# A change to a kernel

A Trainium2 kernel in raw Bass. Each change is traced through the code before it is run; then its result is given, and at the end why.

## The inputs

From the reference program:

~~~python
D_MODEL = 1024
BATCH = 1
SEQ = 512
DEPTH = 2
DEC_BATCH = 8
DEC_SEQ = 1
PAST_LEN = 256
PAGE_SIZE = 128
H_A = 4
DK_A = 128
DV_A = 128
RET_CHUNK = 128
ROPE_BASE = 10000.0
H_B = 4
DH_B = 64
DV_B = 2 * DH_B
Q_BLOCK = 128
N_BUCKETS = 32
MAX_DISTANCE = 128
H_C = 8
DH_C = 64
R_DECAY = 64
R_A = 64
R_V = 32
R_G = 160
LNX_EPS = 64e-5
W_AQ = H_A * DK_A
W_A = H_A * DV_A
W_BQK = H_B * 2 * DH_B
W_B = H_B * DV_B
W_C = H_C * DH_C
D_FF = 4 * D_MODEL
RET_COLS = 2 * W_AQ + 2 * W_A
DIFF_COLS = 2 * W_BQK + W_B
RWKV_COLS = 3 * W_C + R_DECAY + R_A + R_G
GATE_COLS = 3 * D_MODEL
IN_COLS = RET_COLS + DIFF_COLS + RWKV_COLS + GATE_COLS
EPS = 1e-6
kernel_name = 'hybrid_retention_diffattn_rwkv7_decoder_step'
~~~

The reference program's inputs, by name, type and shape:

~~~text
x_prompt: float32 [1, 512, 1024]
x_sample: float32 [8, 1, 1024]
c_prompt: float32 [1, 1024]
c_sample: float32 [8, 1024]
cache_k_diff: float32 [2, 20, 128, 4, 128]
cache_v_diff: float32 [2, 20, 128, 4, 128]
page_table: int32 [8, 2]
state_ret: float32 [2, 8, 4, 128, 128]
state_rwkv: float32 [2, 8, 8, 64, 64]
state_shift: float32 [2, 8, 1, 1824]
rel_bias: float32 [32, 4]
w_ada: float32 [2, 1024, 6144]
b_ada: float32 [2, 6144]
norm1: float32 [2, 1024]
norm2: float32 [2, 1024]
w_in: float32 [2, 1024, 8480]
qk_norm_q: float32 [2, 64]
qk_norm_k: float32 [2, 64]
lambda_q1: float32 [2, 64]
lambda_k1: float32 [2, 64]
lambda_q2: float32 [2, 64]
lambda_k2: float32 [2, 64]
subln_diff: float32 [2, 128]
mu_shift: float32 [2, 1824]
w0: float32 [2, 512]
w_decay_up: float32 [2, 64, 512]
a0: float32 [2, 512]
w_a_up: float32 [2, 64, 512]
w_g_up: float32 [2, 160, 512]
v0: float32 [1, 512]
w_v_down: float32 [1, 512, 32]
w_v_up: float32 [1, 32, 512]
k_k: float32 [2, 512]
k_a: float32 [2, 512]
r_k: float32 [2, 8, 64]
lnx_g: float32 [2, 512]
lnx_b: float32 [2, 512]
w_up_a: float32 [2, 512, 1024]
w_up_b: float32 [2, 512, 1024]
w_up_c: float32 [2, 512, 1024]
w_out: float32 [2, 1024, 1024]
w_ff1: float32 [2, 1024, 4096]
w_ff2: float32 [2, 4096, 1024]
~~~

## The kernel

This version passes the check below. Parts that the changes do not touch are left out, as marked.

~~~python
import math
from contextlib import ExitStack
import numpy as np
import concourse.bass as bass
from concourse import mybir
F32 = mybir.dt.float32
F32R = mybir.dt.float32r
I32 = mybir.dt.int32
ALU = mybir.AluOpType
ACT = mybir.ActivationFunctionType
AX = mybir.AxisListType
P = 128
D = 1024
KD = D // P
SEQ = 512
MT = SEQ // P
DEC = 8
T = SEQ + DEC
# ... lines 19 to 23 left out
HA, DA = 4, 128
HB, DB, DVB = 4, 64, 128
HC, DC = 8, 64
HP = HC // 2
# ... lines 28 to 41 left out
for _n, _w in (("ident", P), ("ones", P), ("blk", P), ("inner", HA * P), ("cross", HA * P), ("keep", 2 * P),
# ... lines 43 to 63 left out
def shape_constants():
# ... lines 65 to 72 left out
    put("ident", np.eye(P))
# ... lines 74 to 78 left out
    put("cross", np.broadcast_to(np.stack([np.exp((i + 1.0) * g) for g in log_g])[None], (P, HA, P)))
    put("tail", np.exp((P - 1.0 - i)[:, None] * log_g[None]))
    put("chunk", np.broadcast_to(np.exp(P * log_g)[None], (P, HA)))
    put("gamma", np.broadcast_to(np.exp(log_g)[None], (P, HA)))
    same = (i[:, None] // CH) == (i[None, :] // CH)
    before = same & (i[:, None] < i[None, :])
# ... lines 85 to 106 left out
    scan[0:SEQ:CH] = 0
    scan[SEQ:] = 0
    put("scan", np.broadcast_to(scan[None], (P, T)))
# ... lines 110 to 133 left out
    put("laminit", np.broadcast_to(np.array([[x, 1.0 - x] for x in li])[None], (P, DEPTH, 2)))
    put("vmix", np.broadcast_to((np.arange(DEPTH) > 0)[None], (P, DEPTH)))
# ... lines 136 to 139 left out
    def next(self, by=1):
        self.j += by
        if self.i is None:
            self.base, self.j = self.base + self.j, 0
            return self.base
        return self.i * self.per + (self.base + self.j)
# ... lines 146 to 160 left out
def build(nc, a, consts, outs):
# ... lines 162 to 165 left out
    V, S, G, PE = nc.vector, nc.scalar, nc.gpsimd, nc.tensor
    with ExitStack() as ctx:
        def sb(name, n, dt=F32, p=P):
            return ctx.enter_context(nc.sbuf_tensor(name, [p, n], dt))
        def aligned(at_byte):
            return -(-at_byte // 32) * 32
        x_at = aligned(nc.sbuf_base)
        xT = sb("xT", KD * T)[:, :].rearrange("p (k t) -> p k t", k=KD)
# ... lines 174 to 179 stand in the diff
        yT = y_raw.rearrange("p (k t) -> p k t", k=12)
        modT = sb("modT", 48 * 9)[:, :].rearrange("p (k s) -> p k s", k=48)
        coef = sb("coef", KD * 9)[:, :].rearrange("p (k s) -> p k s", k=KD)
        csT = sb("csT", KD * 9)[:, :].rearrange("p (k s) -> p k s", k=KD)
        par = sb("par", NPAR)[:, :]
        rows = sb("rows", NROW)[:, :]
        cst = sb("cst", NKEPT)[:, :]
        biasD = sb("biasD", NPG * HB)[:, :].rearrange("p (g h) -> p g h", g=NPG)
# ... lines 188 to 191 left out
        pages = sb("pages", DEC * NPG, I32, 1)[:, :]
        AR = 18688
        arena_at = aligned(nc.sbuf_base)
        arena = sb("arena", AR)[:, :]
        def halves(name, where, offset, n):
            return nc.alloc_sbuf_tensor_at(name, [P, n], F32R, offset=where + 4 * offset)[:, :]
        w_split = [[halves("w_high0", arena_at, 10240, 2048), halves("w_low0", arena_at, 12288, 2048)],
                   [halves("w_high1", arena_at, 14336, 2048), halves("w_low1", arena_at, 16384, 2048)]]
# ... lines 200 to 205 stand in the diff
        def at(base, off, *dims):
            n = 1
            for d in dims:
                n *= d
            ap = base[:, off:off + n]
            if len(dims) == 2:
                return ap.rearrange("p (a b) -> p a b", a=dims[0])
            if len(dims) == 3:
# ... lines 214 to 223 left out
        ident, ones, blk = C("ident"), C("ones"), C("blk")
# ... lines 225 to 229 left out
        sems = {n: sem(n) for n in (
            "split_high", "split_ready", "split_free", "y_split", "slot0_full", "slot1_full", "slot2_full", "slot3_full", "slot0_free", "slot1_free", "slot2_free", "slot3_free", "loaded", "loaded_act", "stored",
            "pe_for_dve", "dve_for_pe", "pe_for_act", "act_for_pe", "dve_for_act", "act_for_dve",
# ... lines 233 to 235 left out
        pe_for_dve, dve_for_pe = sems["pe_for_dve"], sems["dve_for_pe"]
        pe_for_act, act_for_pe = sems["pe_for_act"], sems["act_for_pe"]
# ... lines 238 to 249 left out
        def counts():
            c = {
                "split_high": Count(split_high), "split_ready": Count(split_ready), "split_free": Count(split_free),
                "pe_full": [Count(s) for s in slot_full], "sp_free": [Count(s) for s in slot_free],
                "dve_from_pe": Count(pe_for_dve), "pe_from_dve": Count(dve_for_pe),
                "act_from_pe": Count(pe_for_act), "pe_from_act": Count(act_for_pe),
# ... lines 256 to 264 left out
                def _(g):
                    for s in sems.values():
                        g.sem_clear(s)
        def mm(out, lhsT, rhs, start=True, stop=True):
            return PE.matmul(out, lhsT, rhs, start=start, stop=stop, skip_group_check=True)
        def tr(out, in_):
            return PE.transpose(out, in_, ident[0:in_.shape[0], 0:in_.shape[0]])
        def bc(ap, shape, *dims):
            for d in dims:
                ap = ap.unsqueeze(d)
            return ap.broadcast_to(shape)
        mult, add, sub, amax = ALU.mult, ALU.add, ALU.subtract, ALU.max
# ... lines 277 to 281 left out
            def _(v):
                c["dve"](V.memset(arena[:, 4096:6144], 0.0))
# ... lines 284 to 310 left out
        with nc.Block() as block:
            @block.scalar
            def _(s):
                c["act"](S.activation(arena[0:9, 6144:7168], arena[0:9, 5120:6144], ACT.Sigmoid))
                S.sem_inc(act_for_dve, 1)
            @block.tensor
            def _(pe):
                for k in range(KD):
                    if k >= 4:
                        pe.wait_ge(dve_for_pe, c["pe_from_dve"].next())
                    for m in range(MT):
                        tr(pb[k % 4][:, m * P:(m + 1) * P], arena[:, m * D + k * P:m * D + (k + 1) * P])
                    tr(pb[4 + k % 4][:, 0:DEC], arena[0:DEC, 4096 + k * P:4096 + (k + 1) * P]).then_inc(pe_for_dve, 1)
                pe.wait_ge(dve_for_pe, c["pe_from_dve"].next(5))
                for k in range(KD):
                    t = tr(pb[0][:, k * 9:k * 9 + 9], arena[0:9, 6144 + k * P:6144 + (k + 1) * P])
                t.then_inc(pe_for_dve, 1)
                pe.wait_ge(dve_for_pe, c["pe_from_dve"].next())
                for h in range(HB):
                    mm(pb[h], tab[0:NB + 1, h:h + 1].broadcast_to([NB + 1, P]), toe[0:NB + 1, 0:512])
                    mm(pb[4 + h][:, 0:128], tab[0:NB + 1, h:h + 1].broadcast_to([NB + 1, P]),
# ... lines 332 to 336 left out
            def _(v):
                dv = c["dve"]
                for k in range(KD):
                    v.wait_ge(pe_for_dve, c["dve_from_pe"].next())
                    V.tensor_copy(xT[:, k, 0:SEQ], pb[k % 4])
                    dv(V.tensor_copy(xT[:, k, SEQ:T], pb[4 + k % 4][:, 0:DEC]))
# ... lines 343 to 356 left out
            def _(sp):
                sp.wait_ge(dve_for_sp, c["sp_from_dve"].next())
                sp.dma_start(skew.rearrange("h p u -> p h u"), at(arena, 8192, HB, TOE)).then_inc(loaded, 16)
                sp.dma_start(v_spill, arena[:, 14000:14000 + HP * T]).then_inc(loaded, 16)
                sp.wait_ge(loaded, c["loaded"].next(32))
        clear()
        with nc.Fori(0, DEPTH) as l:
# ... lines 364 to 382 left out
            def split_hi(s, ws, n, slot, u=0, first=True, acts=None):
                if first:
                    s.wait_ge(slot_full[slot], c["pe_full"][slot].next(16))
                t = S.activation(ws[n % 2][0], ring[slot][:, u * 2048:(u + 1) * 2048], ACT.Copy)
                if acts is not None:
                    t = S.activation(acts[0], acts[2], ACT.Copy)
                t.then_inc(split_high, 1)
            def split_lo(v, ws, n, slot, u=0, last=True, acts=None):
                v.wait_ge(split_high, c["split_high"].next())
                t = V.tensor_tensor(ws[n % 2][1], ring[slot][:, u * 2048:(u + 1) * 2048], ws[n % 2][0].bitcast(F32), sub)
                if acts is not None:
                    t = V.tensor_tensor(acts[1], acts[2], acts[0].bitcast(F32), sub)
# ... lines 395 to 443 left out
                def _(pe):
                    for s in range(4):
                        pe.sem_inc(slot_free[s], 1)
            with nc.Block() as block:
                @block.tensor
                def _(pe):
                    tr(pb[0][:, 0:NPAR], arena[0:NPAR, 0:P]).then_inc(pe_for_dve, 1)
# ... lines 451 to 464 left out
                def _(s):
                    s.wait_ge(dve_for_act, c["act_from_dve"].next())
                    c["act"](S.activation(small[:, 6:8], small[:, 4:6], ACT.Exp))
                    S.sem_inc(act_for_dve, 1)
# ... lines 469 to 473 left out
            with nc.Block() as block:
# ... lines 475 to 487 left out
                def _(pe):
                    for i in range(3):
                        for s in range(5):
# ... lines 491 to 496 left out
                            if s:
                                pe.wait_ge(dve_for_pe, c["pe_from_dve"].next())
# ... lines 499 to 520 left out
            def norm_stage(gain, shift0, scale0, spill):
                with nc.Block() as block:
# ... lines 523 to 550 left out
                    def _(pe):
                        sq = at(arena, 0, KD, T)
                        for k in range(KD):
                            if k % 4 == 0:
                                pe.wait_ge(dve_for_pe, c["pe_from_dve"].next())
# ... lines 556 to 571 left out
                    if spill:
                        @block.sync
                        def _(sp):
                            sp.dma_start(x_spill, x_raw).then_inc(stored, 16)
                            sp.wait_ge(stored, c["stored"].next(16))
            norm_stage("norm1", 0, 8, True)
            def token_major(col0, n_blocks):
                with nc.Block() as block:
                    @block.sync
                    def _(sp):
                        for b in range(2, n_blocks):
                            load_w(sp, b % 2, w_in[:, col0 + 512 * b:col0 + 512 * (b + 1)])
                    @block.tensor
                    def _(pe):
                        for n in range(2 * n_blocks):
# ... lines 587 to 589 left out
                            for m in range(5):
                                if u == 0:
                                    pe.wait_ge(act_for_pe, c["pe_from_act"].next())
# ... lines 593 to 603 left out
                    def _(s):
                        S.sem_inc(act_for_pe, 5)
                        split_hi(s, w_split, 0, 0, 0)
                        split_hi(s, w_split, 1, 0, 1, first=False)
                        for b in range(n_blocks):
# ... lines 609 to 611 left out
                            for m in range(5):
# ... lines 613 to 616 left out
                                S.sem_inc(act_for_pe, 1)
# ... lines 618 to 620 left out
                    def _(v):
                        for n in range(2 * n_blocks):
                            split_lo(v, w_split, n, n // 2 % 2, n % 2, last=(n % 2 == 1))
            def heads_to_columns(block_fns, srcs, dst, heads=4, m_tiles=5):
                def pe_part(pe):
                    for n, src in enumerate(srcs):
                        pe.wait_ge(dve_for_pe, c["pe_from_dve"].next())
# ... lines 628 to 644 left out
            with nc.Block() as block:
# ... lines 646 to 650 left out
                st = at(arena, 15872, HA, P)
# ... lines 652 to 706 left out
                def _(pe):
                    pe_part(pe)
                    pe.wait_ge(dve_for_pe, c["pe_from_dve"].next())
                    for n in range(MT):
# ... lines 711 to 714 left out
                        pe.wait_ge(dve_for_pe, c["pe_from_dve"].next())
# ... lines 716 to 722 left out
                        pe.wait_ge(dve_for_pe, c["pe_from_dve"].next())
                    pe.wait_ge(dve_for_pe, c["pe_from_dve"].next())
# ... lines 725 to 729 left out
                    pe.wait_ge(dve_for_pe, c["pe_from_dve"].next())
# ... lines 731 to 735 left out
                    pe.wait_ge(dve_for_pe, c["pe_from_dve"].next())
# ... lines 737 to 740 left out
                def _(sp):
# ... lines 742 to 746 left out
                    sp.dma_start(Lo(ret_p).rearrange("o h d e -> d (o h) e"), st).then_inc(stored, 16)
# ... lines 748 to 771 left out
                def _(sp):
                    prefetch(sp, w_in[:, DIFF0:DIFF0 + 512], w_in[:, DIFF0 + 512:DIFF0 + 1024])
                @block.scalar
                def _(s):
                    c["act"](S.activation(sg, Z(3), ACT.Sigmoid))
                    act_root(s, ms, DA)
                @block.vector
                def _(v):
                    dv = c["dve"]
                    head_rms(v, dv, oa, sq, ms, 20, DA)
                    dv(V.tensor_tensor(sg, sg, Z(3), mult))
                    dv(V.tensor_tensor(oa, oa, sg, mult))
                    dve_part(v)
                @block.tensor
                def _(pe):
                    pe_part(pe)
# ... lines 788 to 791 left out
            with nc.Block() as block:
# ... lines 793 to 796 left out
                def _(v):
                    dv = c["dve"]
                    dv(V.tensor_scalar(BR("qn"), BR("qn"), DB ** -0.5, None, mult))
                    for n, (z, g) in enumerate(((zq, "qn"), (zk, "kn"))):
                        head_rms(v, dv, z, sq, ms[n], 40, DB)
                        zg = z.rearrange("p m (g d) -> p (m g) d", d=DB)
                        dv(V.tensor_tensor(zg, zg, bc(BR(g), [P, 40, DB], 1), mult))
                    V.sem_inc(dve_for_sp, 1)
                    dve_part(v)
                @block.scalar
                def _(s):
                    for n in range(2):
                        act_root(s, ms[n], DB)
                @block.tensor
                def _(pe):
                    pe_part(pe)
                @block.sync
                def _(sp):
                    sp.dma_start(biasT, bass.AP(tensor=skew.tensor, offset=P - 1,
                                                ap=[[TOE - 1, P], [P * TOE, HB], [1, SEQ]])).then_inc(loaded, 16)
                    sp.wait_ge(loaded, c["loaded"].next(16))
                    sp.wait_ge(dve_for_sp, c["sp_from_dve"].next())
                    for z, op, os in ((zk, k_p, k_s), (zv, v_p, v_s)):
                        sp.dma_start(Lo(op).rearrange("o (m p) h d -> p (o m) (h d)", p=P), z[:, 0:MT, :]).then_inc(stored, 16)
                        sp.dma_start(Lo(os).rearrange("b o h d -> b (o h d)"), z[0:DEC, MT, :]).then_inc(stored, 16)
                    sp.wait_ge(stored, c["stored"].next(64))
            ob = at(arena, 0, 5, 512)
            with nc.Block() as block:
# ... lines 825 to 833 left out
                def _(v):
                    dv = c["dve"]
                    for n in range(NU + 1):
                        if n < NU:
# ... lines 838 to 843 left out
                            for cc in range(2):
                                V.tensor_tensor(sn[:, cc, 0:kw], pb[2 * (n % 2) + cc][:, 0:kw], biasT[:, h, SEQ - kw:SEQ],
                                                add).then_inc(scores_read, 1)
# ... lines 847 to 849 left out
                        if n:
# ... lines 851 to 859 left out
                            V.scalar_tensor_tensor(aw[(n - 1) % 2][:, 0:kw], pn[:, 0, 0:kw], t8[:, 6:7], pn[:, 1, 0:kw],
                                                   mult, sub).then_inc(weights_ready, 1)
                            v.wait_ge(weights_ready, n)
                @block.scalar
                def _(s):
                    for n in range(NU + 2):
# ... lines 866 to 874 left out
                        if 1 <= n <= NU:
# ... lines 876 to 879 left out
                            S.activation(aT[(n - 1) % 2][:, 0:qb + 1, :], at(pb[4 + (n - 1) % 2], 0, MT, P)[:, 0:qb + 1, :],
                                         ACT.Copy).then_inc(turned_read, 1)
# ... lines 882 to 915 left out
            with nc.Block() as block:
# ... lines 917 to 943 left out
                def _(v):
# ... lines 945 to 947 left out
                    for b in range(DEC):
                        v.wait_ge(pe_for_dve, c["dve_from_pe"].next())
                        v.wait_ge(page_full[b % 2], 32 * (b // 2 + 1))
                        dv(V.tensor_tensor(prod, pg[b % 2], bc(pb[b % 2], [P, NPG, 512], 1), mult))
                        dv(V.tensor_reduce(scr[:, :, b, :], prod.rearrange("p g (x d) -> p g x d", d=DB), AX.X, add))
                        V.sem_inc(page_free, 1)
                        V.sem_inc(dve_for_pe, 1)
                    for g in range(NPG):
                        sg_ = scr[:, g].rearrange("p b (h c) -> p b h c", c=2)
                        dv(V.tensor_tensor(sg_, sg_, bc(biasD[:, g, :], [P, DEC, HB, 2], 1, 3), add))
                    dv(V.tensor_tensor(prod[0:DEC, 0, :], zqd[0:DEC, :], zk[0:DEC, MT, :], mult))
                    dv(V.tensor_reduce(own, prod[0:DEC, 0, :].rearrange("p (x d) -> p x d", d=DB), AX.X, add))
                    ow = own.rearrange("p (h c) -> p h c", c=2)
                    dv(V.tensor_tensor(ow, ow, bc(bias0[0:DEC], [DEC, HB, 2], 2), add))
                    dv(V.tensor_tensor(sown[0:DEC], bc(own, [DEC, DEC, 8], 1), bc(ident[0:DEC, 0:DEC], [DEC, DEC, 8], 2), mult))
# ... lines 963 to 965 left out
                    dv(V.tensor_reduce(st4[0:64, 0:1], srow[0:64], AX.X, amax))
# ... lines 967 to 972 left out
                    dv(V.tensor_tensor(comb[0:64], C("c0")[0:64], comb[0:64], sub))
# ... lines 974 to 987 left out
                def _(s):
                    s.wait_ge(dve_for_act, c["act_from_dve"].next())
                    c["act"](S.activation(srow[0:64], srow[0:64], ACT.Exp, bias=st4[0:64, 1:2],
                                          accum_out=st4[0:64, 2:3]))
                    S.sem_inc(act_for_dve, 1)
                @block.tensor
                def _(pe):
                    pe.wait_ge(dve_for_pe, c["pe_from_dve"].next())
                    for b in range(DEC):
                        if b >= 2:
                            pe.wait_ge(dve_for_pe, c["pe_from_dve"].next())
                        mm(pb[b % 2], ident[0:DEC, b:b + 1].broadcast_to([DEC, P]), zqd[0:DEC, :]).then_inc(pe_for_dve, 1)
                    pe.wait_ge(dve_for_pe, c["pe_from_dve"].next(3))
                    for g in range(NPG):
                        tr(pb[0][0:64, g * P:(g + 1) * P], scr[:, g].rearrange("p b x -> p (b x)"))
                    mm(pb[0][0:64, PAST:PAST + 1], sown[0:DEC].rearrange("p b x -> p (b x)"),
                       ones[0:DEC, 0:1]).then_inc(pe_for_dve, 1)
                    pe.wait_ge(dve_for_pe, c["pe_from_dve"].next())
# ... lines 1006 to 1008 left out
                    pe.wait_ge(dve_for_pe, c["pe_from_dve"].next())
# ... lines 1010 to 1019 left out
                    pe.wait_ge(dve_for_pe, c["pe_from_dve"].next())
                    for h in range(HB):
                        t = tr(pb[3][0:DEC, h * P:(h + 1) * P], odT[:, h * DEC:(h + 1) * DEC])
                    t.then_inc(pe_for_dve, 1)
            with nc.Block() as block:
# ... lines 1025 to 1028 left out
                def _(sp):
                    prefetch(sp, w_in[:, RW0:RW0 + 512], w_in[:, RW0 + 512:RW0 + 1024])
                @block.scalar
                def _(s):
                    act_root(s, ms, DVB)
                @block.vector
                def _(v):
                    dv = c["dve"]
                    head_rms(v, dv, ob, sq, ms, 20, DVB)
                    og = ob.rearrange("p m (g d) -> p (m g) d", d=DVB)
                    dv(V.tensor_tensor(og, og, bc(BR("subln"), [P, 20, DVB], 1), mult))
                    dve_part(v)
                @block.tensor
                def _(pe):
                    pe_part(pe)
# ... lines 1044 to 1048 left out
            r_, k_, v_ = zs[:, 0:4, :], zs[:, 4:8, :], zs[:, 8:12, :]
# ... lines 1050 to 1054 left out
            with nc.Block() as block:
                @block.sync
                def _(sp):
                    for b in range(2, 4):
                        c0 = RW0 + 512 * b
                        load_w(sp, b % 2, w_in[:, c0:min(c0 + 512, GATE0)])
                @block.tensor
                def _(pe):
                    for n in range(8):
                        fm_unit(pe, w_split, n, hT[0], hT[1], n % 2 * 4, c["pe_from_act"], pe_for_act,
                                n_tiles=4 if n < 6 else 3, first=(n % 2 == 0), last=(n % 2 == 1))
                    c["pe_from_act"].skip(4)
                @block.scalar
                def _(s):
                    S.sem_inc(act_for_pe, 4)
                    split_hi(s, w_split, 0, 0, 0)
                    split_hi(s, w_split, 1, 0, 1, first=False)
                    for b in range(4):
# ... lines 1073 to 1075 left out
                        for ct in range(4 if b < 3 else 3):
                            mc = 32 if b == 3 and ct == 2 else P
                            s.wait_ge(pe_for_act, c["act_from_pe"].next())
                            for half in range(2):
                                c["act"](S.activation(z[0:mc, 4 * b + ct, half * TH:(half + 1) * TH],
                                                      pb[4 * half + ct][0:mc, 0:TH], ACT.Copy))
                            S.sem_inc(act_for_pe, 1)
# ... lines 1083 to 1085 left out
                def _(v):
                    for n in range(8):
                        split_lo(v, w_split, n, n // 2 % 2, n % 2, last=(n % 2 == 1))
            with nc.Block() as block:
                prev_rows = arena[0:DEC, 15600:15600 + RT * P]
                prevT = at(arena, 17520, RT, DEC)
                last_rows = x_raw[0:9, 0:RT * P]
# ... lines 1093 to 1108 left out
                def _(pe):
                    pe.wait_ge(loaded, c["loaded"].base + 112)
                    for t in range(RT):
                        mc = P if t < 14 else 32
                        tr(pb[0][0:mc, t * DEC:(t + 1) * DEC], prev_rows[:, t * P:t * P + mc])
                    for t in range(RT):
                        mc = P if t < 14 else 32
                        i = tr(pb[1 + t // 4][0:9, (t % 4) * P:(t % 4) * P + mc], z[0:mc, t, SEQ - 1:T])
                    i.then_inc(pe_for_dve, 1)
                @block.vector
                def _(v):
# ... lines 1120 to 1124 left out
                    V.sem_inc(dve_for_sp, 1)
                    dv(V.tensor_copy(prevT[:, 0:14], at(pb[0], 0, 14, DEC)))
                    dv(V.tensor_copy(prevT[0:32, 14], pb[0][0:32, 14 * DEC:15 * DEC]))
                    for lo, hi, mc in ((0, 14, P), (14, 15, 32)):
                        dv(V.tensor_tensor(zs[0:mc, lo:hi, 1:SEQ], z[0:mc, lo:hi, 0:SEQ - 1], z[0:mc, lo:hi, 1:SEQ], sub))
                        dv(V.tensor_scalar(zs[0:mc, lo:hi, 0:1], z[0:mc, lo:hi, 0:1], -1.0, None, mult))
                        dv(V.tensor_tensor(zs[0:mc, lo:hi, SEQ:T], prevT[0:mc, lo:hi], z[0:mc, lo:hi, SEQ:T], sub))
                    for t in range(RT):
                        mc = P if t < 14 else 32
# ... lines 1134 to 1140 stand in the diff
            vdn = at(arena, 6240, T)
            vkeep = at(arena, 15600, HP, T)
            with nc.Block() as block:
                @block.sync
                def _(sp):
                    sp.dma_start(y3.rearrange("p k t -> p (k t)"), v_spill).then_inc(loaded, 16)
                    sp.wait_ge(dve_for_sp, c["sp_from_dve"].next())
                    sp.dma_start(v_spill, arena[:, 15600:15600 + HP * T]).then_inc(stored, 16)
                    sp.wait_ge(stored, c["stored"].next(16))
# ... lines 1150 to 1156 left out
                def _(pe):
                    pe.wait_ge(act_for_pe, c["pe_from_act"].next())
                    up(pe, w_up2, slice(0, 64), wdad).then_inc(pe_for_act, 1)
                    pe.wait_ge(act_for_pe, c["pe_from_act"].next())
                    up(pe, w_up2, slice(64, 128), wdad).then_inc(pe_for_act, 1)
                    pe.wait_ge(act_for_pe, c["pe_from_act"].next())
                    for k in range(HP):
                        for half in range(2):
                            t = mm(pb[half][0:32, 0:TH], w_vd[:, k, :], v_[:, k, half * TH:(half + 1) * TH],
                                   start=(k == 0), stop=(k == HP - 1))
                    t.then_inc(pe_for_act, 1)
                    pe.wait_ge(act_for_pe, c["pe_from_act"].next())
                    up(pe, w_vu, slice(0, 32), vdn).then_inc(pe_for_act, 1)
                    pe.wait_ge(dve_for_pe, c["pe_from_dve"].next())
# ... lines 1171 to 1174 left out
                    pe.wait_ge(dve_for_pe, c["pe_from_dve"].next())
                    for m in range(5):
                        r = P if m < MT else DEC
                        for hp in range(HP):
                            t = mm(pb[5][0:r, m * 8 + hp * 2:m * 8 + hp * 2 + 2], y3[:, hp, m * P:m * P + r], C("pair"))
                    t.then_inc(pe_for_dve, 1)
                    pe.wait_ge(dve_for_pe, c["pe_from_dve"].next())
                    for n in range(5):
                        for hp in range(HP):
                            t = tr(pb[n][0:DEC, hp * P:(hp + 1) * P], dvec[:, n, hp, :])
                    t.then_inc(pe_for_dve, 1)
                @block.scalar
                def _(s):
                    ac = c["act"]
                    ac(S.activation(wdad[0:64], wdad[0:64], ACT.Tanh))
                    S.sem_inc(act_for_pe, 1)
# ... lines 1191 to 1200 left out
                    S.sem_inc(act_for_pe, 1)
                    bias_sigmoid(z1, "a0")
                    S.sem_inc(act_for_pe, 1)
                    s.wait_ge(pe_for_act, c["act_from_pe"].next())
                    for half in range(2):
                        ac(S.activation(vdn[0:32, half * TH:(half + 1) * TH], pb[half][0:32, 0:TH], ACT.Copy))
                    S.sem_inc(act_for_pe, 1)
# ... lines 1208 to 1215 left out
                    ac(S.activation(dvec[:, 0], z0[:, :, SEQ:T], ACT.Exp))
# ... lines 1217 to 1221 left out
                    ac(S.activation(z0, y3, ACT.Exp, scale=-1.0))
# ... lines 1223 to 1225 left out
                def _(v):
# ... lines 1227 to 1232 left out
                    dv(V.tensor_tensor(y3, y3, v_, sub))
                    dv(V.scalar_tensor_tensor(vkeep, y3, vm, v_, mult, add))
                    V.sem_inc(dve_for_sp, 1)
                    dv(V.tensor_tensor(y3, y3, z2, mult))
                    dv(V.tensor_tensor(v_, v_, y3, add))
# ... lines 1238 to 1245 left out
                    for ct in range(HP):
                        ka = PR("k_a")[:, ct:ct + 1]
                        dv(V.tensor_scalar(y3[:, ct], z1[:, ct], ka, ka, mult, sub))
                    dv(V.scalar_tensor_tensor(k_, y3, 1.0, k_, add, mult))
# ... lines 1250 to 1257 left out
                    dv(V.tensor_copy(dvec[:, 1], k_[:, :, SEQ:T]))
                    dv(V.tensor_scalar(dvec[:, 2], z2[:, :, SEQ:T], -1.0, None, mult))
                    dv(V.tensor_copy(dvec[:, 3], z1[:, :, SEQ:T]))
                    dv(V.tensor_copy(dvec[:, 4], r_[:, :, SEQ:T]))
                    v.wait_ge(act_for_dve, c["dve_from_act"].next())
                    V.sem_inc(dve_for_pe, 1)
                    for ct in range(HP):
                        dv(V.tensor_tensor_scan(y3[:, ct], C("scan"), z0[:, ct], 0.0, mult, add))
                    dv(V.tensor_tensor(z0, y3, z0, sub))
                    V.sem_inc(dve_for_act, 1)
                    v.wait_ge(act_for_dve, c["dve_from_act"].next())
                    dv(V.scalar_tensor_tensor(z2, z2, -1.0, z0, mult, mult))
                    V.sem_inc(dve_for_act, 1)
                    v.wait_ge(act_for_dve, c["dve_from_act"].next())
                    dv(V.tensor_tensor(z1, z1, z0, mult))
                    dv(V.tensor_tensor(k_, k_, z0, mult))
                    dv(V.tensor_tensor(r_, r_, y3, mult))
# ... lines 1275 to 1281 stand in the diff
                t1 = at(arena, 17648, 2, HP, DC)
                u = at(small, 320, 2, HP)
                @block.sync
                def _(sp):
                    sr = L("state_rwkv").rearrange("b (q g) i j -> g i b q j", g=2)
                    so = Lo(rwkv_s).rearrange("b (q g) i j -> g i b q j", g=2)
                    for g in range(2):
                        for b in range(DEC):
                            sp.dma_start(ds_[g * 64:(g + 1) * 64, b], sr[g, :, b]).then_inc(loaded, 16)
                    sp.wait_ge(dve_for_sp, c["sp_from_dve"].next())
                    for g in range(2):
                        for b in range(DEC):
                            sp.dma_start(so[g, :, b], ds_[g * 64:(g + 1) * 64, b]).then_inc(stored, 16)
# ... lines 1295 to 1336 stand in the diff
            c["loaded"].skip(256)
            vtok = at(arena, 15600, 5, 512)
            btok = at(arena, 0, MT, 512)
            ktok = at(arena, 11960, MT, 512)
            with nc.Block() as block:
                @block.tensor
                def _(pe):
                    for n, src in enumerate((v_, z1, k_)):
                        if n:
                            pe.wait_ge(dve_for_pe, c["pe_from_dve"].next())
                        for m in range(MT):
                            for hp in range(HP):
                                t = tr(pb[m][:, hp * P:(hp + 1) * P], src[:, hp, m * P:(m + 1) * P])
                        if n == 0:
                            for hp in range(HP):
                                t = tr(pb[4][0:DEC, hp * P:(hp + 1) * P], src[:, hp, SEQ:T])
                        t.then_inc(pe_for_dve, 1)
                @block.vector
                def _(v):
                    dv = c["dve"]
                    for n, dst in enumerate((vtok, btok, ktok)):
                        v.wait_ge(pe_for_dve, c["dve_from_pe"].next())
                        for m in range(MT):
                            dv(V.tensor_copy(dst[:, m], pb[m]))
                        if n == 0:
                            dv(V.tensor_copy(dst[0:DEC, MT], pb[4][0:DEC, :]))
                        V.sem_inc(dve_for_pe, 1)
            c["pe_from_dve"].skip(1)
# ... lines 1365 to 1373 left out
                def _(v):
                    c["dve"](V.memset(stb, 0.0))
            keep = C("keep", 2, P)
            level = C("level", 6, P)
            with nc.Block() as block:
                @block.tensor
                def _(pe):
                    turn = c["pe_from_dve"]
                    for m in range(MT):
# ... lines 1383 to 1385 left out
                        if m:
                            pe.wait_ge(act_for_pe, c["pe_from_act"].next())
                        for n, (left, right) in enumerate(((z1, z2), (z1, r_), (k_, z2), (k_, r_))):
                            for g in range(2):
                                gs = slice(g * 64, (g + 1) * 64)
                                for hp in range(HP):
                                    t = mm(pb[2 * n + g][:, hp * P:(hp + 1) * P], left[gs, hp, tok], right[gs, hp, tok])
                        t.then_inc(pe_for_dve, 1)
                        for lv in range(6):
                            for g in range(2):
                                pe.wait_ge(dve_for_pe, turn.next())
                                for hp in range(HP):
                                    t = mm(pb[g][:, hp * P:(hp + 1) * P], m_ba[:, g, hp, :],
                                           ident if lv == 0 else xm[:, g, hp, :])
                                t.then_inc(pe_for_dve, 1)
                            for g in range(2):
                                pe.wait_ge(dve_for_pe, turn.next())
                                for hp in range(HP):
                                    hs = slice(hp * P, (hp + 1) * P)
                                    t = mm(pb[4 + g][:, hs], m1[:, g, hp, :], ident if lv == 0 else xt[:, g, hp, :])
                                    if 0 < lv < 5:
                                        t = mm(pb[2 + g][:, hs], xt[:, g, hp, :], m1[:, g, hp, :])
                                t.then_inc(pe_for_dve, 1)
                        for cc in range(2):
# ... lines 1410 to 1413 left out
                            for hp in range(HP):
                                mm(pb[0][r, hp * P:(hp + 1) * P], z2[:, hp, tk], stb[:, hp, :], start=(hp == 0), stop=False)
# ... lines 1416 to 1423 left out
                            for hp in range(HP):
                                hs = slice(hp * P, (hp + 1) * P)
                                mm(pb[3][:, hs], btok[r, m, hs], uu[r, hs], stop=False)
                                t = mm(pb[3][:, hs], ktok[r, m, hs], vtok[r, m, hs], start=False)
                            if cc:
                                pe.wait_ge(act_for_pe, c["pe_from_act"].next())
                            for hp in range(HP):
                                t = mm(pb[2][r, hp * P:(hp + 1) * P], r_[:, hp, tk], stb[:, hp, :], start=(hp == 0), stop=False)
# ... lines 1432 to 1437 left out
                    for hp in range(HP):
                        t = tr(pb[0][:, hp * P:(hp + 1) * P], stb[:, hp, :])
                    t.then_inc(pe_for_dve, 1)
                    c["pe_from_act"].skip(1)
                @block.vector
                def _(v):
                    dv = c["dve"]
                    done = c["dve_from_pe"]
                    for m in range(MT):
                        v.wait_ge(pe_for_dve, done.next())
                        for n, (dst, kp) in enumerate(((m_ba, 0), (m_br, 1), (m_ka, 0), (m_kr, 1))):
                            for g in range(2):
                                dv(V.tensor_tensor(dst[:, g], at(pb[2 * n + g], 0, HP, P), bc(keep[:, kp], [P, HP, P], 1), mult))
                        V.sem_inc(dve_for_pe, 2)
                        for lv in range(6):
                            for g in range(2):
                                v.wait_ge(pe_for_dve, done.next())
                                dv(V.tensor_tensor(m1[:, g], at(pb[g], 0, HP, P), bc(level[:, lv], [P, HP, P], 1), mult))
                                V.sem_inc(dve_for_pe, 1)
                            for g in range(2):
                                v.wait_ge(pe_for_dve, done.next())
                                if lv == 0:
                                    V.tensor_tensor(xm[:, g], m1[:, g], bc(ident, [P, HP, P], 1), add)
                                elif lv < 5:
                                    V.tensor_tensor(xm[:, g], xm[:, g], at(pb[2 + g], 0, HP, P), add)
                                dv(V.tensor_tensor(xt[:, g], bc(ident, [P, HP, P], 1) if lv == 0 else xt[:, g],
                                                   at(pb[4 + g], 0, HP, P), add))
                                if lv < 5:
                                    V.sem_inc(dve_for_pe, 1)
                        for cc in range(2):
# ... lines 1468 to 1477 left out
                            dv(V.tensor_tensor(upd, at(pb[3], 0, HP, P), bc(blk, [P, HP, P], 1), mult))
                            dv(V.tensor_tensor(stb, stb, upd, add))
                            dv(V.tensor_tensor(stb, stb, bc(dend[:, :, 2 * m + cc], [P, HP, P], 2), mult))
# ... lines 1481 to 1485 left out
                def _(s):
                    for n in range(2 * MT):
                        r = slice(n % 2 * 64, (n % 2 + 1) * 64)
                        s.wait_ge(pe_for_act, c["act_from_pe"].next())
                        c["act"](S.activation(ytok[r, n // 2], pb[2][r], ACT.Copy))
                        S.sem_inc(act_for_pe, 1)
                @block.sync
                def _(sp):
                    sp.wait_ge(dve_for_sp, c["sp_from_dve"].next())
                    o = Lo(rwkv_p).rearrange("o (q g) i j -> g i (o q) j", g=2)
                    for g in range(2):
                        sp.dma_start(o[g], at(arena, 7264, HP, P)[g * 64:(g + 1) * 64, :, g * 64:(g + 1) * 64]).then_inc(stored, 16)
                    sp.wait_ge(stored, c["stored"].next(32))
            with nc.Block() as block:
# ... lines 1500 to 1502 left out
                pe_part, dve_part = heads_to_columns(None, [ytok], yT[:, 8:12, :])
                @block.sync
                def _(sp):
                    load_w(sp, 0, w_in[:, GATE0:GATE0 + 512])
                @block.scalar
                def _(s):
                    s.wait_ge(dve_for_act, c["act_from_dve"].next())
                    c["act"](S.activation(ms, ms, ACT.Sqrt, bias=eps_ln, scale=1.0 / DC))
                    S.sem_inc(act_for_dve, 1)
                @block.tensor
                def _(pe):
                    for m in range(5):
                        r = P if m < MT else DEC
                        mm(pb[m][0:r], gd[:, 0, m * P:m * P + r], w_g1, stop=False)
                        t = mm(pb[m][0:r], gd[0:32, 1, m * P:m * P + r], w_g2, start=False)
                    t.then_inc(pe_for_dve, 1)
                    pe_part(pe)
                @block.vector
                def _(v):
                    dv = c["dve"]
                    yg = ytok.rearrange("p m (g d) -> p (m g) d", d=DC)
                    vg = vtok.rearrange("p m (g d) -> p (m g) d", d=DC)
                    sg_ = sq.rearrange("p m (g d) -> p (m g) d", d=DC)
                    dv(V.tensor_reduce(mu_, yg, AX.X, add))
                    dv(V.tensor_scalar(mu_, mu_, 1.0 / DC, None, mult))
                    dv(V.tensor_tensor(yg, yg, bc(mu_, [P, 40, DC], 2), sub))
                    dv(V.tensor_tensor(sq, ytok, ytok, mult))
                    dv(V.tensor_reduce(ms, sg_, AX.X, add))
# ... lines 1531 to 1533 left out
                    dv(V.tensor_tensor(yg, yg, bc(ms, [P, 40, DC], 2), mult))
# ... lines 1535 to 1547 left out
            with nc.Block() as block:
# ... lines 1549 to 1552 left out
                def _(sp):
                    for q in range(6):
                        n, og = q // 2, q % 2
                        g0 = GATE0 + n * D + og * 512
                        if q:
                            load_w(sp, 0, w_in[:, g0:g0 + 512])
                        load_w4(sp, 1, L(names[n])[:, og * 512:(og + 1) * 512])
                    prefetch(sp, L("w_out")[:, 0:512], L("w_out")[:, 512:1024])
# ... lines 1561 to 1571 left out
                def _(s):
                    split_hi(s, w_split, 0, 0, 0)
                    split_hi(s, w_split, 1, 0, 1, first=False)
                    for q in range(6):
                        s.wait_ge(split_free, c["split_free"].next())
                        split_hi(s, w_split, 3 * q + 2, 1)
                        for ct in range(4):
# ... lines 1579 to 1582 left out
                            S.sem_inc(act_for_pe, 1)
# ... lines 1584 to 1632 left out
            with nc.Block() as block:
                @block.sync
                def _(sp):
                    sp.dma_start(x_raw, x_spill).then_inc(loaded, 16)
                    w1 = L("w_ff1")
                    prefetch(sp, w1[:, 0:512], w1[:, 512:1024])
                @block.tensor
                def _(pe):
                    for n in range(4):
                        if n < 2:
                            pe.wait_ge(dve_for_pe, c["pe_from_dve"].next())
                        fm_unit(pe, w_split, n, msp[0], msp[1], n % 2 * 4, c["pe_from_dve"] if n else None, pe_for_dve,
                                first=(n % 2 == 0), last=(n % 2 == 1))
                    c["pe_from_dve"].skip(4)
# ... lines 1647 to 1678 left out
            with nc.Block() as block:
# ... lines 1680 to 1691 left out
                def _(pe):
                    for n in range(16):
                        fm_unit(pe, f_split, n, hT[0], hT[1], n % 2 * 4, c["pe_from_act"], pe_for_act,
                                first=(n % 2 == 0), last=(n % 2 == 1))
                    c["pe_from_act"].skip(4)
                @block.scalar
                def _(s):
                    S.sem_inc(act_for_pe, 4)
                    split_hi(s, f_split, 0, 0, 0)
                    split_hi(s, f_split, 1, 0, 1, first=False)
                    for b in range(8):
# ... lines 1703 to 1705 left out
                        for ct in range(4):
# ... lines 1707 to 1710 left out
                            S.sem_inc(act_for_pe, 1)
# ... lines 1712 to 1732 left out
                def _(sp):
                    w2 = L("w_ff2")
                    for og in range(2):
                        for kg in range(0 if og else 2, 4):
                            load_w(sp, kg % 2, w2[kg * 1024:(kg + 1) * 1024, og * 512:(og + 1) * 512])
                @block.tensor
                def _(pe):
                    for n in range(16):
                        fm_unit(pe, f_split, n, fsp[0], fsp[1], n % 2 * 4, c["pe_from_dve"], pe_for_dve,
                                first=(n % 8 == 0), last=(n % 8 == 7))
                    c["pe_from_dve"].skip(4)
                @block.scalar
                def _(s):
                    for n in range(16):
                        if n == 9:
                            s.wait_ge(dve_for_act, c["act_from_dve"].next())
                        elif n >= 2:
                            s.wait_ge(split_free, c["split_free"].next())
                        split_hi(s, f_split, n, n // 2 % 2, n % 2, first=(n % 2 == 0), acts=ffu(n))
                    s.wait_ge(split_free, c["split_free"].next())
# ... lines 1753 to 1768 left out
        with nc.Block() as block:
            @block.tensor
            def _(pe):
                for m in range(5):
                    if m >= 3:
                        pe.wait_ge(dve_for_pe, c["pe_from_dve"].next())
                    r = P if m < MT else DEC
                    for k in range(KD):
                        t = tr(pb[2 * (m % 3) + k // 4][0:r, (k % 4) * P:(k % 4 + 1) * P], xT[:, k, m * P:m * P + r])
                    t.then_inc(pe_for_dve, 1)
            @block.vector
            def _(v):
                for m in range(5):
                    r = P if m < MT else DEC
                    v.wait_ge(pe_for_dve, c["dve_from_pe"].next())
                    for j in range(2):
                        c["dve"](V.tensor_copy(arena[0:r, m * D + j * 512:m * D + (j + 1) * 512], pb[2 * (m % 3) + j][0:r]))
                    V.sem_inc(dve_for_pe, 1)
                    V.sem_inc(dve_for_sp, 1)
            @block.sync
            def _(sp):
                for m in range(5):
                    sp.wait_ge(dve_for_sp, c["sp_from_dve"].next())
                    if m < MT:
                        sp.dma_start(y_p[0, m * P:(m + 1) * P, :], arena[:, m * D:(m + 1) * D]).then_inc(stored, 16)
                    else:
                        sp.dma_start(y_s.rearrange("b o d -> b (o d)"), arena[0:DEC, m * D:(m + 1) * D]).then_inc(stored, 16)
                sp.wait_ge(stored, c["stored"].next(80))
# ... lines 1797 to 1822 left out
~~~

## The check

Each version is built for the chip and then run in the instruction-level simulator with its race detector on. The run must end, and the outputs must be finite and agree with the reference within bounds. A version can fail by a data race, a semaphore race, a deadlock, NaN or inf, wrong values, a read of memory that it has not written, or a refusal by the build. The simulator fills memory that was never written with NaN and refuses most reads of bytes that still belong to an earlier tile.

## Change 1, to the kernel above

~~~diff
--- before.py
+++ after.py
@@ -174,6 +174,7 @@
         x_raw = xT.rearrange("p k t -> p (k t)")
         h_raw = [sb(f"h_{n}", KD * T + P - DEC, F32R)[:, :] for n in ("high", "low")]
         hT = [h[:, 0:KD * T].rearrange("p (k t) -> p k t", k=KD) for h in h_raw]
+        ring_at = aligned(nc.sbuf_base)
         ring = [sb("ring0", 4096)[:, :], sb("ring1", 4096)[:, :], None, None]
         y_at = aligned(nc.sbuf_base)
         y_raw = sb("yT", 12 * T)[:, :]
@@ -200,6 +201,8 @@
         f_split = [[halves("f_high0", y_at, 0, 2048), halves("f_low0", y_at, 2048, 2048)],
                    [halves("f_high1", y_at, 4096, 2048), halves("f_low1", arena_at, 16640, 2048)]]
         y_split = [halves("y_high", x_at, 0, HP * T), halves("y_low", x_at, HP * T, HP * T)]
+        tok_split = [halves("tok_high", x_at, 0, 2560), halves("tok_low", ring_at, 4096 + 1536, 2560)]
+        tok_place = halves("tok_place", arena_at, 0, DEC * P).rearrange("p (b n) -> p b n", b=DEC)
         m_split = [halves("m_high", arena_at, 4160, KD * T), halves("m_low", y_at, 0, KD * T)]
         ring[2], ring[3] = arena[:, 6300:10396], arena[:, 10396:14492]
         pb = [ctx.enter_context(nc.psum_tensor(f"pb{i}", [P, 512], F32))[:, :] for i in range(8)]
@@ -1134,7 +1137,7 @@
                         dv(V.scalar_tensor_tensor(zs[0:mc, t, :], zs[0:mc, t, :], PR("mu")[0:mc, t:t + 1], z[0:mc, t, :], mult, add))
             c["loaded"].skip(112)
             dvec = at(arena, 6760, 5, HP, DEC)
-            tokv = at(x_raw, 0, 5, 512)
+            tokv = [x.rearrange("p (n c) -> p n c", n=5) for x in tok_split]
             bonus = at(small, 200, 5, HC)
             dend = at(small, 256, HP, 8)
             yd = at(small, 288, HP, DEC)
@@ -1275,7 +1278,8 @@
                     dv(V.tensor_copy(dend, y3[:, :, CH - 1:SEQ:CH]))
                     v.wait_ge(pe_for_dve, c["dve_from_pe"].next())
                     for n in range(5):
-                        dv(V.tensor_copy(tokv[0:DEC, n], pb[n][0:DEC, :]))
+                        dv(V.tensor_copy(tokv[0][0:DEC, n], pb[n][0:DEC, :]))
+                        dv(V.tensor_tensor(tokv[1][0:DEC, n], pb[n][0:DEC, :], tokv[0][0:DEC, n].bitcast(F32), sub))
             ytok = at(x_raw, 0, 5, 512)
             with nc.Block() as block:
                 ds_ = at(arena, 15600, DEC, HP, DC)
@@ -1295,42 +1299,48 @@
                     sp.wait_ge(stored, c["stored"].next(256))
                 @block.tensor
                 def _(pe):
-                    for q in range(4):
-                        if q:
+                    pe.wait_ge(act_for_pe, c["pe_from_act"].next())
+                    for b in range(DEC):
+                        if b >= 2:
                             pe.wait_ge(dve_for_pe, c["pe_from_dve"].next())
-                        for n in range(5):
-                            x = tokv[0:DEC, n, :].rearrange("b (q g j) -> b g q j", g=2, j=DC)
-                            for b2 in range(2):
-                                for g in range(2):
-                                    b = 2 * q + b2
-                                    t = mm(pb[n][g * 64:(g + 1) * 64, b2 * 256:(b2 + 1) * 256],
-                                           ident[0:DEC, b:b + 1].broadcast_to([DEC, 64]), x[:, g])
+                        for n in (2, 0, 3, 1, 4):
+                            for g in (1, 0):
+                                for x in range(2):
+                                    row = tokv[x][0:DEC, n, :].rearrange("b (q g j) -> b g q j", g=2, j=DC)
+                                    t = mm(pb[n][0:(g + 1) * 64, b % 2 * 256:(b % 2 + 1) * 256],
+                                           tok_place[0:DEC, b, (1 - g) * 64:P], row[:, g],
+                                           start=(g == 1 and x == 0), stop=(g == 0 and x == 1))
                         t.then_inc(pe_for_dve, 1)
-                    pe.wait_ge(dve_for_pe, c["pe_from_dve"].next())
+                    pe.wait_ge(dve_for_pe, c["pe_from_dve"].next(3))
                     for hp in range(HP):
                         t = tr(pb[5][0:DEC, hp * P:(hp + 1) * P], yd[:, hp, :])
                     t.then_inc(pe_for_dve, 1)
+                @block.scalar
+                def _(s):
+                    S.activation(tok_place[0:DEC, :, 0:64], bc(ident[0:DEC, 0:DEC], [DEC, DEC, 64], 2), ACT.Copy, scale=0.0)
+                    c["act"](S.activation(tok_place[0:DEC, :, 64:P], bc(ident[0:DEC, 0:DEC], [DEC, DEC, 64], 2), ACT.Copy))
+                    S.sem_inc(act_for_pe, 1)
                 @block.vector
                 def _(v):
                     dv = c["dve"]
                     v.wait_ge(loaded, c["loaded"].base + 256)
-                    for q in range(4):
-                        s2 = ds_[:, 2 * q:2 * q + 2]
-                        sf, tf = s2.rearrange("p b q j -> p (b q) j"), t1.rearrange("p b q j -> p (b q) j")
-                        w3, k3, a3, b3, r3 = (at(pb[n], 0, 8, DC) for n in range(5))
-                        uf = u.rearrange("p b q -> p (b q)")
+                    for b in range(DEC):
+                        st = ds_[:, b]
+                        w3, k3, a3, b3, r3 = (at(pb[n], b % 2 * 256, HP, DC) for n in range(5))
+                        ub = u[:, b % 2]
+                        vv = v_[:, :, SEQ + b:SEQ + b + 1].rearrange("p q o -> p (q o)")
                         v.wait_ge(pe_for_dve, c["dve_from_pe"].next())
-                        dv(V.tensor_tensor(tf, sf, a3, mult))
-                        dv(V.tensor_reduce(uf, tf, AX.X, add))
-                        dv(V.tensor_tensor(sf, sf, w3, mult))
-                        dv(V.tensor_tensor(tf, b3, bc(uf, [P, 8, DC], 2), mult))
-                        dv(V.tensor_tensor(sf, sf, tf, add))
-                        vv = v_[:, :, SEQ + 2 * q:SEQ + 2 * q + 2].rearrange("p q b -> p b q")
-                        dv(V.tensor_tensor(t1, at(pb[1], 0, 2, HP, DC), bc(vv, [P, 2, HP, DC], 3), mult))
-                        dv(V.tensor_tensor(sf, sf, tf, add))
-                        dv(V.tensor_tensor(tf, sf, r3, mult))
-                        dv(V.tensor_reduce(yd[:, :, 2 * q:2 * q + 2].rearrange("p q b -> p b q"), t1, AX.X, add))
+                        V.tensor_tensor(t1[:, 1], k3, bc(vv, [P, HP, DC], 2), mult)
+                        dv(V.tensor_tensor(t1[:, 0], st, a3, mult))
+                        V.tensor_tensor(st, st, w3, mult)
+                        dv(V.tensor_reduce(ub, t1[:, 0], AX.X, add))
+                        dv(V.tensor_tensor(t1[:, 0], b3, bc(ub, [P, HP, DC], 2), mult))
+                        dv(V.tensor_tensor(t1[:, 0], t1[:, 0], t1[:, 1], add))
+                        dv(V.tensor_tensor(st, st, t1[:, 0], add))
+                        dv(V.tensor_tensor(t1[:, 0], st, r3, mult))
                         V.sem_inc(dve_for_pe, 1)
+                        dv(V.tensor_reduce(yd[:, :, b:b + 1].rearrange("p q o -> p (q o)"), t1[:, 0], AX.X, add))
+                    V.sem_inc(dve_for_pe, 1)
                     V.sem_inc(dve_for_sp, 1)
                     v.wait_ge(pe_for_dve, c["dve_from_pe"].next())
                     dv(V.tensor_copy(ytok[0:DEC, MT], pb[5][0:DEC, :]))
~~~

### Trace

1. The hunks, in order.
- Setup: `ring_at` records the address before `ring0`. No bytes are added.
- Aliases: `tok_high` is at x_at, floats 0..2559. `tok_low` is at ring_at, floats 5632..8191. `tok_place` is at arena floats 0..1023. All three are F32R.
- `tokv` becomes a pair of [P, 5, 512] views.
- Previous block's tail: each of the five banks `pb[0..4]` is copied to high, and the remainder goes to low.
- State step, PE: four trips of two tokens become eight trips of one token. Each trip uses half of every bank, `b % 2 * 256`. The matmuls use `tok_place` and waits on `dve_for_pe` and `act_for_pe` change.
- State step, ACT: a new block fills `tok_place` and increments `act_for_pe`.
- State step, DVE: the loop works per token on `ds_`, `t1`, `u`, `yd` and `pb[0..4]`.

2. Addresses. `ring0` and `ring1` hold 4096 floats each, so floats 5632..8191 are floats 1536..4095 of `ring1` and end exactly at its end. Is anything live there? The weights of RW block b=3 were consumed by the split before that block closed. The next printed loads are `load_w(sp, 0, ...)` into slot 0, and later `load_w4(sp, 1, ...)`. The placement of `w_up2`, `w_vd`, `w_vu`, `w_g1` and `w_g2` is left out. The offset 1536 leaves the head of `ring1` alone, and no printed line puts live bytes above it.

3. `tok_high` covers the bytes of the former `tokv` at x_raw 0..2559, which were already scratch there. `ytok` is the same region: its row MT is written at floats 2048..2559 by `tensor_copy(ytok[0:DEC, MT], pb[5]...)`. Is the PE still reading tok_high n=4 then? That copy waits on the increment of the `pb[5]` transposes, which follow all token matmuls. TensorE matmuls complete in program order, so this closes.

4. `tok_place` at arena 0..1023. `btok` is later placed at arena 0 and written from `z1` without harming a live source, and `dvec` starts at 6760. `vdn` at 6240 equals 12*520, which fits z rows starting at arena 0, so the bytes belong to `z0`. Its last printed uses are the k_ and z1 products, both in the previous block. `ds_` is at 15600 and `t1` at 17648, both clear of it.

5. Filling `tok_place`. `bc(ident[0:DEC,0:DEC],[DEC,DEC,64],2)` is [8,8,1] spread to [8,8,64], which matches both destinations. `scale=0.0` gives zeros from finite input. The first activation has no increment of its own. The second goes through `c["act"]`, then `S.sem_inc(act_for_pe, 1)`. The Trainium skill calls the ScalarE queue strict FIFO. The two write disjoint columns, and the PE waits once for that one increment. The count closes at 1 and 1.

6. Operand values. For g=1 the weights are `tok_place[0:8, b, 0:128]`: 64 zero columns, then 64 copies of selector b. Output is partitions 0..127. For g=0 they are columns 64..127, with output partitions 0..63. Order is g=1 high (start), g=1 low, g=0 high, g=0 low (stop). Rows 64..127 receive the g=1 token row; rows 0..63 receive zero and then the g=0 row. Both operands are F32R, K is 8 and N is 4*64 = 256, which equals half a bank. High plus low restores the value, so arithmetic closes.

7. Accumulation bits. `start` at b=1 in the upper half of `pb[n]` clears the bits of the whole bank. Does that damage b=0 in the lower half? Only bits are cleared, and the b=0 group was already complete. The data stays, and the matmuls of one n are adjacent, so no two groups are open together. This closes.

8. Semaphores. PE: one `pe_for_dve` increment per b gives 8, plus 1 for the transpose; DVE waits 8 + 1. DVE: one `dve_for_pe` increment per b gives 8, plus one after the loop for 9. PE waits once for each of b=2..7, which is 6, then `next(3)`, giving 9. No deadlock follows. Final `yd` is covered, because the last reduce goes through `dv` before the ninth increment.

9. DVE operands. `ub` is [P,4], and `bc(ub,[P,HP,DC],2)` is [P,4,64]. `vv` is [P,4]. Trip b=0: `t1[:,1]` from `pb[1]` is issued without `dv`, then `t1[:,0]` from `pb[2]` with it. In-place `st*w3` follows that wait, so the earlier read of `st` is complete. The `ub` reduce goes through `dv` before b3 and `ub` are used. Both bare writes precede a `dv` instruction on a strict FIFO engine, before their results are read. Data hazards within DVE close.

10. PE against DVE, first trips. At b=0 the PE writes floats 0..255 of `pb[2], pb[0], pb[3], pb[1], pb[4]`, then increments `pe_for_dve` by 1. At b=1, `if b >= 2` is false, so the PE goes straight on to floats 256..511 of the same five banks. DVE is released by the b=0 increment and reads floats 0..255 of `pb[1]`, `pb[2]`, `pb[0]`, `pb[3]` and `pb[4]`. Does anything order those reads against the b=1 writes? The only DVE to PE increment for b=0 comes after the r3 product, and the PE first waits for it at b=2.

11. Do separate halves make that safe? Bytes do not overlap, but a bank is 512 floats. The g=1 matmul writes all 128 partitions and DVE reads all 128, so every quadrant is shared. The Trainium skill's PSUM page says that TensorE writing and VectorE reading one bank × quadrant together raise `PSUM_COLLISION`, even at disjoint columns, and that guarding must be by bank × quadrant. Before the change, the wait at q=1 came after all DVE reads of q=0, so this overlap is new.

12. Can the order n = 2, 0, 3, 1, 4 keep the engines apart? DVE starts with `pb[1]` while the PE works on `pb[2]`, each n costing four matmuls of 256 columns. DVE moves to `pb[2]` after one 256-element instruction. No semaphore separates these, so the stagger is timing only. Middle trip b=4: the PE waits for the increment of b=2, then writes the lower halves while DVE handles b=3 in the upper halves, the same pattern. Last trip b=7 overlaps the reads of b=6 likewise. The pair is unordered on every trip.

13. The high/low writes in the previous block: copy through `dv`, then a subtract with one PSUM input and one SBUF input, after the PE increment. The later block reads them as F32R under the same names. This closes, as do `dve_for_sp` and the state store after the loop.

14. Weighing. Addresses, values and counts hold on the printed lines, with the unseen weight placement in `ring1` a smaller doubt. The prominent fault is the half-bank double buffering: TensorE writes one half of `pb[0..4]` while VectorE may read the other half in the same quadrants, starting at b=1 with no wait between. The forecast is a PSUM bank conflict. What remains uncertain is whether the check judges order by bank or by byte.

Verdict before the run: it fails with a data race (chance of passing: 36 in 100).

### Result

The version failed with a data race.

~~~text
PsumBankConflict: PSUM bank conflict (core 0): DVE READ(pb1) and the earlier PE WRITE(pb1) both use PSUM bank 1, partitions 0-31, and nothing orders them: the earlier instruction is PE instruction #2347 and engine DVE is only synchronized with PE instructions through #2331.
Prior Instruction I-5807 :  PE Matmult out=[dt.float32@pb1_set+256:[[512, 64], [1, 256]]] in=[dt.float32r@tok_low_60_set+512:[[2560, 8], [128, 4], [1, 64]], dt.float32r@tok_place_61_set+192:[[1024, 8], [1, 64]]] start_tensor_calc=False stop_tensor_calc=True tile_size=(32, 64) tile_position=(0, 0) 
Current Instruction I-5953 : DVE TensorTensor wait:S[pe_for_dve]>=66 out=[dt.float32@arena_set+17904:[[18688, 128], [1, 256]]] in=[dt.float32@pb1_set:[[512, 128], [1, 256]], dt.float32@arena_set+12472:[[18688, 128], [520, 4], [0, 64]]] op=AluOpType.mult 
~~~

## Trying a fix

Steps 10 and 11 found it: PE #2347 is token 1's sixteenth matmul after #2331, token 0's last, and DVE reads `pb1` for token 0 at `pe_for_dve` 66. The repair must give consecutive tokens disjoint banks; waiting every trip would remove the intended double buffering.

~~~diff
--- before.py
+++ after.py
@@ -1308,5 +1308,5 @@
                                 for x in range(2):
                                     row = tokv[x][0:DEC, n, :].rearrange("b (q g j) -> b g q j", g=2, j=DC)
-                                    t = mm(pb[n][0:(g + 1) * 64, b % 2 * 256:(b % 2 + 1) * 256],
+                                    t = mm(pb[b % 2 * 3 + n // 2][0:(g + 1) * 64, n % 2 * 256:(n % 2 + 1) * 256],
                                            tok_place[0:DEC, b, (1 - g) * 64:P], row[:, g],
                                            start=(g == 1 and x == 0), stop=(g == 0 and x == 1))
@@ -1327,5 +1327,5 @@
                     for b in range(DEC):
                         st = ds_[:, b]
-                        w3, k3, a3, b3, r3 = (at(pb[n], b % 2 * 256, HP, DC) for n in range(5))
+                        w3, k3, a3, b3, r3 = (at(pb[b % 2 * 3 + n // 2], n % 2 * 256, HP, DC) for n in range(5))
                         ub = u[:, b % 2]
                         vv = v_[:, :, SEQ + b:SEQ + b + 1].rearrange("p q o -> p (q o)")
~~~

Even tokens fill banks 0 to 2 and odd tokens banks 3 to 5, so the wait from b=2 orders every reuse. A later `start` in a shared bank clears bits only of a finished group. `pb[5]` is newly used by odd tokens, but its final transposes follow the ninth increment. Counts are unchanged. The left-out weight placement in `ring1` and a fault hidden behind the first remain the risk. Chance of passing: 84 in 100.

The patched version passed the check.

The run confirms that, with consecutive tokens in disjoint banks, the check finds no fault; the patched version was not run on a chip. The patch cures the fault: the accesses that could meet now lie in different banks, and no wait was added. The overlap of one token's matmuls with the previous token's reads is kept, at the price of `pb[5]` holding odd tokens. The printed lines show no second place to mend.

## Why change 1 failed

The rule that decides the case is in the Trainium skill's page on PSUM: guard PSUM by bank × quadrant, since disjoint columns of one bank still collide. Before the change, the wait at each q after the first came after all DVE reads of the previous q.

A chip would be harmed if the accesses overlap: the page reports `PSUM_COLLISION` with mostly wrong reads. That is not run here.

The trace in hindsight. The forecast was right. Steps 10 and 11 decided it, and both hold. Step 12 is false in "The pair is unordered on every trip": PE trip b=0 has no earlier token's reads to meet, so the pairs are b=1..7 against b=0..6, seven in eight trips. Step 14's doubt whether order is judged "by bank or by byte" is settled: by bank and partitions. Steps 2 and 4 rested on left-out placements of weights and of `z0`; the patched version keeps those addresses, so the check did not object to them. Step 9 relied on the left-out `dv` helper.

To carry over. When a PSUM double buffer is made from column halves of one bank, check whether one engine can write one half while another reads the other in the same quadrants. If no semaphore orders them, either add one that does or put the two buffers in different banks.
